# A change to a kernel

A Trainium2 kernel in raw Bass. Each change is traced through the code before it is run; then its result is given, and at the end why.

## The inputs

From the reference program:

~~~python
D_MODEL = 1024
BATCH = 1
SEQ = 512
DEPTH = 1
PLE_DIM = 256
HEAD_DIM = 64
A_Q_HEADS = 8
A_KV_HEADS = 2
A_GROUP = A_Q_HEADS // A_KV_HEADS
A_WINDOW = 128
B_HEADS = 8
B_PATTERNS = ((128, 1), (512, 4), (2048, 16))
N_HEADS_TOTAL = A_Q_HEADS + B_HEADS
A_Q = A_Q_HEADS * HEAD_DIM
A_KV = A_KV_HEADS * HEAD_DIM
B_W = B_HEADS * HEAD_DIM
D_IN = A_Q + 2 * A_KV + 3 * B_W
D_MIX = A_Q + B_W
D_FF = 2816
NUM_BUCKETS = 32
MAX_DISTANCE = 2048
BLOCK = 128
EPS = 1e-6
NEG_INF = -1e30
DEPTH_2 = 2
CTX_LEN = 256
GRID_W = 64
FOURIER_WIDTH = D_MODEL // 4
N_FOURIER_HEADS = 4
FOURIER_HEAD_DIM = FOURIER_WIDTH // N_FOURIER_HEADS
V_HEAD_DIM = 64
QK_NOPE_DIM = 64
QK_ROPE_DIM = 32
QK_HEAD_DIM = QK_NOPE_DIM + QK_ROPE_DIM
N_MLA_HEADS = (D_MODEL - FOURIER_WIDTH) // V_HEAD_DIM
MLA_WIDTH = N_MLA_HEADS * V_HEAD_DIM
Q_LORA_RANK = 384
KV_LORA_RANK = 128
MIX_WIDTH = FOURIER_WIDTH + MLA_WIDTH
IN_PROJ_WIDTH = FOURIER_WIDTH + Q_LORA_RANK + KV_LORA_RANK + QK_ROPE_DIM
def setup_inputs(seed=0):
    out = dict(first_inputs(seed))
    for name, value in second_inputs(seed + 1).items():
        if name != "x":
            out[name + "_2"] = value
    return out
def setup_inputs(seed=0):
    import zlib
    import numpy as np
    out = dict(_drawn_inputs(seed))
    spreads = {}
    factors = {'sinks': 8.0,
     'ffn2_pre_g': 2.878,
     'ffn2_post_g': 4.119,
     'ple_pre_g': 5.462,
     'ctx_2': 7.904,
     'c_ctx_2': 2.847,
     'b_ada_2': 3.662,
     'g_mix_2': 8.0,
     'b_fourier_2': 8.0,
     'g_q_a_2': 8.0,
     'w_q_b_2': 3.04,
     'g_kv_a_2': 8.0,
     'g_ffn_2': 8.0,
     'b_dw_2': 8.0,
     'g_final_2': 2.829}
    for name, (base, spread) in spreads.items():
        noise = np.random.default_rng([zlib.crc32(name.encode()), seed]).standard_normal(out[name].shape)
        drawn = base * np.exp(spread * noise) if base else spread * noise
        out[name] = __import__('jax').numpy.asarray(drawn.astype(out[name].dtype))
    for name, factor in factors.items():
        out[name] = (out[name] * factor).astype(out[name].dtype)
    return out
~~~

## The kernel

This version passes the check below. Parts that the changes do not touch are left out, as marked.

~~~python
from contextlib import ExitStack
import math
import numpy as np
import concourse.bass as bass
from concourse import mybir
F32 = mybir.dt.float32
F32R = mybir.dt.float32r
ALU = mybir.AluOpType
ACT = mybir.ActivationFunctionType
AX_X = mybir.AxisListType.X
P = 128
D = 1024
KD = D // P
# ... lines 14 to 16 left out
SLAB = 8 * P
RAW = 2
HL = 4
BODY = 4
HD = 64
N_BUCKETS = 32
NTAB = 640
NEG = -1e30
EPS = 1e-6
MLA_H, NOPE, ROPE = 12, 64, 32
MLA_SCALE = (NOPE + ROPE) ** -0.5
NMOD = 48
# ... lines 29 to 63 left out
    def __init__(self):
        self.at, self.n = {}, 0
# ... lines 66 to 68 left out
COLS = Cols()
# ... lines 70 to 78 left out
    def __init__(self, sem, primed=0):
        self.sem, self.n, self.primed = sem, primed, primed
    def span(self, units):
        s = Span(self.sem, self.n)
        self.n += units
        return s
class Span:
    def __init__(self, sem, base):
        self.sem, self.base = sem, base
    def wait(self, e, k):
        v = self.base + k + 1
        if not isinstance(v, int) or v > 0:
            e.wait_ge(self.sem, v)
# ... lines 92 to 121 left out
def build(nc, d):
    ctx = ExitStack()
    with ctx:
# ... lines 125 to 134 left out
        KB = 1024
        cols = sb("cols", [P, COLS.n])
# ... lines 137 to 139 left out
        mod = sb("mod", [P, 2, NMOD, 2])
        gains = sb("gains", [P, 2, 2, 2, KD])
        sinks = sb("sinks", [P, 16])
        rel = sb("rel", [N_BUCKETS + 1, 16])
# ... lines 144 to 149 left out
        cx = sb("cx", [P, KD, TC])
# ... lines 151 to 155 left out
        XN = place["next"]
        xnh = sb("xnh", [P, KD, TL], F32R)
        xnl = sb("xnl", [P, KD, TL], F32R)
        HM = place["next"]
# ... lines 160 to 170 left out
        nt = dict(sq=sb("nt_sq", [P, 4, TL], at=HM + 60 * KB), rstd=rstd, tmp=tmp)
        fsb = sb("fsb", [P, 4, TL], at=XN)
        pn_ffn = dict(sq=sb("pf_sq", [P, 4, TL], at=XN + 8 * KB), rstd=rstd, tmp=tmp)
# ... lines 174 to 180 left out
        onehot = sb("onehot", [N_BUCKETS + 1, 2, NTAB], at=HM)
# ... lines 182 to 193 left out
        sg = sb("sg", [P, KD, TL], at=HM)
# ... lines 195 to 197 left out
        q2 = sb("q2", [96, MLA_H, TL], at=HM)
# ... lines 199 to 216 left out
        yout = sb("yout", [P, KD, TL], at=XN)
        ps = ctx.enter_context(nc.psum_tensor("ps", [P, 8, TL], F32))
        def sem(name):
            return ctx.enter_context(nc.semaphore(name))
# ... lines 221 to 226 stand in the diff
        s_krope = sem("krope_spread")
        s_cload = sem("conditioning_loaded")
        s_block2 = sem("block2_loads")
        raw_full = [sem(f"raw_full{i}") for i in range(RAW)]
# ... lines 231 to 234 left out
        for name, primed in (
# ... lines 236 to 239 left out
                ("tmp", 0), ("xn_hi", 0), ("xn", 0), ("upd", 0), ("ev_a", 4), ("ev_d", 4),
                ("qst", 0), ("S", 0), ("mx", 0), ("negm", 0), ("exp", 0), ("es", 0), ("tot", 0), ("rinv", 0),
# ... lines 242 to 248 stand in the diff
            count[kind] += n
            return b
        def col(name, n=0):
            return cols[:, bass.ds(COLS.at[name] + n, 1)]
        hi_done, lo_done, used = r["slab_hi"].span(0), r["slab_lo"].span(0), r["slab_used"].span(0)
        def load(e, s0, i):
            lo_done.wait(e, s0 + BODY * i - RAW)
            e.dma_start(raw[:, s0 % RAW, :], d["ws"][bass.ds(s0 + BODY * i, 1)].rearrange("a p n -> (a p) n")) \
                .then_inc(raw_full[s0 % RAW], 16)
        def split_hi(e, s0, i=0):
            if isinstance(i, int) and s0 + BODY * i >= count["slabs"]:
                return
            e.wait_ge(raw_full[s0 % RAW], 16 * (s0 // RAW + 1) + 16 * (BODY // RAW) * i)
            used.wait(e, s0 + BODY * i - HL)
            e.activation(whi[:, s0 % HL, :], raw[:, s0 % RAW, :], ACT.Copy).then_inc(hi_done.sem, 1)
        def split_lo(e, s0, i=0):
            if isinstance(i, int) and s0 + BODY * i >= count["slabs"]:
                return
            hi_done.wait(e, s0 + BODY * i)
            e.tensor_tensor(wlo[:, s0 % HL, :], raw[:, s0 % RAW, :], whi[:, s0 % HL, :].bitcast(F32),
                            ALU.subtract).then_inc(lo_done.sem, 1)
        def slab(s0):
            return whi[:, s0 % HL, :], wlo[:, s0 % HL, :]
        def ring_act(e, base, n, evac=lambda j, i: None):
            def step(j, i):
                used.wait(e, base + BODY * i + j)
                evac(j, i)
                split_hi(e, base + j + HL, i)
            units(e, n, BODY, step)
        def ring_dve(e, base, n, evac=lambda j, i: None):
# ... lines 279 to 283 left out
        def ring_pe(e, base, n, mms):
            def step(j, i):
                lo_done.wait(e, base + BODY * i + j)
                mms(j, i, *slab(base + j)).then_inc(used.sem, 1)
            units(e, n, BODY, step)
# ... lines 289 to 294 left out
        def dense(e, out, w, acts, T, kb=KD, wait_k=None):
            for k in range(kb):
                if wait_k is not None:
                    wait_k(k)
                act = acts[k] if isinstance(acts, list) else tuple(a[:, k, 0:T] for a in acts)
                mm = mm3(e, out, blk(w, k), act, k == 0, k == kb - 1)
# ... lines 301 to 319 stand in the diff
                e.wait_ge(s_setup, 16 * self.LOADS)
            def pool(self, e):
                for n, (dst, v) in enumerate(((ones[:], 1.0), (rel[N_BUCKETS:N_BUCKETS + 1, :], 1.0), (eps[:, 0:1], EPS),
                                              (eps[:, 1:2], 4 * EPS))):
                    self.const.wait(e, n - 1)
                    e.memset(dst, v).then_inc(self.const.sem, 1)
                self.const.wait(e, 3)
                for ro in r.values():
                    if ro.primed:
# ... lines 329 to 349 stand in the diff
                e.wait_ge(s_tab, 32)
            def pe(self, e):
                self.wait(e)
                self.const.wait(e, 1)
                for m in range(2):
                    for c in range(2):
                        mm = e.matmul(ps[0:8, 2 * m + c, 0:320], rel[:, 8 * m:8 * m + 8],
                                      onehot[:, m, c * 320:(c + 1) * 320], start=True, stop=True)
                mm.then_inc(self.mm.sem, 1)
                self.tsb.wait(e, 0)
            def dve(self, e):
# ... lines 361 to 367 stand in the diff
                self.bank = bank
                self.srcs, self.ready, self.T, self.dim, self.t = srcs, ready, T, dim, t
                self.gain, self.shift, self.outs, self.plain = gain, shift, outs, plain
# ... lines 371 to 378 left out
            def act_squares(self, e, first=0, last=None):
                for n in range(first, self.n if last is None else last):
                    self.ready(e, n)
                    if n >= 4:
                        self.ss.wait(e, (n - 4) // 2)
                    e.activation(self.t["sq"][:, n % 4, 0:self.T], self.srcs[n], ACT.Square).then_inc(self.sq.sem, 1)
# ... lines 385 to 392 left out
            def pe_stats(self, e, first=0, last=None):
                for p in range(first, self.pairs if last is None else last):
                    if 2 * p + 1 < self.n:
                        self.acc.wait(e, p)
                    else:
                        self.sq.wait(e, 2 * p)
                    e.matmul(ps[:, self.bank, 0:self.T], ones[:], self.t["sq"][:, 2 * p % 4, 0:self.T], start=p == 0,
                             stop=p == self.pairs - 1, skip_group_check=True).then_inc(self.ss.sem, 1)
            def act_std(self, e, half=False):
                self.ss.wait(e, self.pairs - 1)
                f = 4.0 if half else 1.0
                e.activation(self.t["rstd"][:, 0:self.T], ps[:, self.bank, 0:self.T], ACT.Sqrt,
                             scale=f / self.dim, bias=eps[:, int(half):int(half) + 1]).then_inc(self.std.sem, 1)
            def dve_rstd(self, e):
                self.std.wait(e, 0)
                e.reciprocal(self.t["rstd"][:, 0:self.T], self.t["rstd"][:, 0:self.T]).then_inc(self.rs.sem, 1)
            def act_hi(self, e):
                for n in range(self.n):
                    self.tmp.wait(e, n)
                    e.activation(self.outs[0][:, n, 0:self.T], self.t["tmp"][:, n % 2, 0:self.T], ACT.Identity,
                                 bias=self.shift(n)).then_inc(self.hi.sem, 1)
            def dve_tiles(self, e):
                self.rs.wait(e, 0)
                def lo(n):
# ... lines 417 to 435 left out
        class Modulation:
            def __init__(self, l):
                self.l, self.first = l, take("ada", NMOD)
                self.prod, self.prod_d = r["prod"].span(NMOD), r["prod_d"].span(NMOD)
                self.acc = r["mod_acc"].span(2 * NMOD)
                self.mod, self.gain = r["mod"].span(1), r["gain"].span(4)
            def pool(self, e):
                setup.silu.wait(e, 0)
                def tile(j, i):
                    a = 2 * i + j
                    e.wait_ge(ada_full[j], 16 * (self.first // 2 + 1) + 16 * i)
                    self.acc.wait(e, 2 * a - 2)
                    e.tensor_tensor(prod[:], ada[:, j, :], silu_c[:, 0, :], ALU.mult).then_inc(self.prod.sem, 1)
                units(e, NMOD, 2, tile)
            def dve(self, e, a, slot):
                self.prod.wait(e, a)
                e.tensor_tensor(ada[:, slot, :], ada[:, slot, :], silu_c[:, 1, :], ALU.mult).then_inc(self.prod_d.sem, 1)
            def act(self, e, a, slot):
                for v, (done, p_) in enumerate(((self.prod, prod[:]), (self.prod_d, ada[:, slot, :]))):
                    done.wait(e, a)
                    e.activation(p_, p_, ACT.Copy, accum_out=mod[:, self.l, bass.ds(a, 1), v]).then_inc(self.acc.sem, 1)
            def finish(self, e):
                self.acc.wait(e, 2 * NMOD - 1)
                l, c = self.l, COLS.at[f"b_ada{self.l}"]
                e.tensor_tensor(mod[:, l], mod[:, l], cols[:, c:c + NMOD].unsqueeze(2).broadcast_to([P, NMOD, 2]),
                                ALU.add).then_inc(self.mod.sem, 1)
                self.mod.wait(e, 0)
                for st in range(2):
                    for w, (g0, g) in enumerate(((8, "g_mix"), (32, "g_ffn"))):
                        c = COLS.at[f"{g}{l}"]
                        e.scalar_tensor_tensor(out=gains[:, l, st, w, :], in0=mod[:, l, g0:g0 + KD, st], scalar=1.0,
                                               in1=cols[:, c:c + KD], op0=ALU.add, op1=ALU.mult) \
                            .then_inc(self.gain.sem, 1)
        class Tiles:
            def __init__(self, units_):
                self.units = units_
            def wait(self, e, n):
# ... lines 473 to 500 stand in the diff
                super().__init__()
                self.norm = Norm(srcs, ready, TL, D, t, gain)
                self.half, self.early, self.gain, self.next = half, early, gain, None
                self.upd = r["upd"].span(KD)
                on_dve, on_pool = r["x"].span(KD - len(self.POOL)), r["xp"].span(len(self.POOL))
                dve_tiles = [n for n in range(KD) if n not in self.POOL]
# ... lines 507 to 538 left out
        class GateUp(Phase):
            def __init__(self, T, xn, conv=None, mods=None):
# ... lines 541 to 548 left out
            def pe(self, e):
                T, acts = self.T, (xnh, xnl)
                def mms(j, i, hi, lo):
                    if j % 2 == 0:
                        self.h.wait(e, 2 * i + j // 2 - 2)
                    mm = dense(e, ps[:, j, 0:T], (hi, lo), acts, T,
                               wait_k=(lambda k: self.xn.wait(e, k)) if j == 0 else None)
                    return mm
# ... lines 557 to 592 left out
            def pool(self, e):
                if self.mods is not None:
                    self.mods.pool(e)
# ... lines 596 to 638 left out
        class Down(Phase):
            SH = KF // 2
            def __init__(self, T, gu, stream=None, gate=None, x_role=None):
# ... lines 642 to 657 left out
            def bank(self, n):
# ... lines 659 to 663 left out
            def pe(self, e):
                T = self.T
                def step(hf, b, j, i, k):
                    lo_done.wait(e, b + BODY * i + j)
                    if hf == 0:
                        self.gu.h_lo.wait(e, 2 * k + 1)
                    w = slab(b + j)
                    for kk in range(2):
                        act = tuple(h[:, bass.ds(2 * k + kk, 1), 0:T].rearrange("p a t -> p (a t)") for h in (hmh, hml))
                        for n in range(4):
# ... lines 674 to 679 stand in the diff
                    used.wait(e, b + BODY * i + j)
                    split_hi(e, b + j + HL, i)
                    if self.gate is None and hf == 1 and isinstance(k, int) and k == 0:
                        for n in range(4):
                            e.activation(fsb[:, n, :], ps[:, self.bank(n), :], ACT.Copy).then_inc(self.fsb.sem, 1)
                        self.post.norm.act_squares(e, 0, 4)
# ... lines 686 to 691 stand in the diff
                for n in range(4 * hf, 4 * hf + 4):
                    e.scalar_tensor_tensor(out=xs[:, n, 0:T], in0=ps[:, self.bank(n), 0:T], scalar=self.gate(n),
                                           in1=xs[:, n, 0:T], op0=ALU.mult, op1=ALU.add).then_inc(self.out.sem, 1)
            def dve(self, e):
                def step(hf, b, j, i, k):
                    used.wait(e, b + BODY * i + j)
                    a = self.mod_tile(hf, k)
                    if a is not None:
                        self.gu.mods.dve(e, a, a % 2)
                    split_lo(e, b + j + HL, i)
                    if self.gu.mods is not None and hf == 1 and isinstance(k, int) and k == 2:
# ... lines 703 to 714 stand in the diff
                    down.fsb.wait(e, n)
                else:
                    used.wait(e, down.base + 2 * Down.SH - 1)
            srcs = [fsb[:, n, :] if n < 4 else ps[:, n - 4, :] for n in range(KD)]
            down.post = PostNorm(srcs, f_ready, pn_ffn, lambda n: col(post_gain, n), True, 4)
# ... lines 720 to 730 stand in the diff
                self.cp_a, self.cp_d = r["cp_a"].span(n), r["cp_d"].span(n if dsplit else 0)
                self.qst, self.o = r["qst"].span(heads), r["o"].span(heads)
                if bias:
# ... lines 734 to 737 left out
            def cols_of(self, qt):
                t = self.tiles(qt)
                return t[0] * P, len(t) * P
# ... lines 741 to 747 stand in the diff
                    self.S.wait(e, self.tt * (h - 1) - 1)
                    self.qst.wait(e, h - 1)
                    src = self.q[0:self.dk, bass.ds(h + self.q0, 1), 0:T].rearrange("p a t -> p (a t)")
                    e.tensor_copy(self.qst_buf[0:self.dk, j, 0:T], src).then_inc(self.qst.sem, 1)
# ... lines 752 to 757 left out
            def pe(self, e):
                self.ready(e)
                def scores(b, j):
                    u, h, par, qt = self.unit(b, j)
                    self.exp.wait(e, u - 2)
                    if qt == 0:
                        self.qst.wait(e, h)
                        if self.bias:
                            e.wait_ge(strip_full[par], 16 * (self.strips0 + b + 1))
# ... lines 767 to 778 left out
                def turn(b, j):
                    u, h, par, qt = self.unit(b, j)
# ... lines 781 to 789 left out
                def pv(b, j):
                    u, h, par, qt = self.unit(b, j)
# ... lines 792 to 805 left out
            def dve(self, e):
                def rowmax(b, j):
                    u, h, par, qt = self.unit(b, j)
# ... lines 809 to 871 left out
            def __init__(self, mix, n, tt, outs, ready):
                super().__init__()
                self.mix, self.n, self.tt = mix, n, tt
                self.outs, self.ready = outs, ready
                self.mm, self.hi, self.out = r["mt_mm"].span(n), r["mt_hi"].span(n), r["mt"].span(n)
# ... lines 877 to 895 left out
        class InProj1(Phase):
            def __init__(self, xn):
                super().__init__()
                self.xn, self.qb = xn, setup.qb
                self.base = take("slabs", 18)
                self.a, self.v = r["ev_a"].span(18), r["ev_d"].span(18)
                self.vt = r["vt"].span(5)
# ... lines 903 to 941 left out
            def dve(self, e):
# ... lines 943 to 948 left out
                def values(c):
                    self.vt.wait(e, c)
                    src = ps[:, 4 + c % 2, :].rearrange("p (t c) -> p t c", c=P)
# ... lines 952 to 970 left out
        class OutProj(Phase):
            def __init__(self, T, acts, ready, stream=None, gate=None, x_role=None):
                super().__init__()
                self.T, self.acts, self.ready, self.stream, self.gate = T, acts, ready, stream, gate
                self.base = take("slabs", KD)
                self.out = r["ev_a"].span(KD) if gate is None else r[x_role].span(KD)
            def pe(self, e):
                self.ready(e)
                def mms(j, i, hi, lo):
# ... lines 980 to 987 stand in the diff
                    n = BODY * i + j
                    e.activation(f_hm[:, bass.ds(n, 1), :].rearrange("p a t -> p (a t)"), ps[:, j, :],
                                 ACT.Identity, bias=col("b_out", n)).then_inc(self.out.sem, 1)
                ring_act(e, self.base, KD, evac)
            def dve(self, e):
                if self.gate is None:
                    return ring_dve(e, self.base, KD)
                xs, T = self.stream
                def evac(j, i):
                    n = BODY * i + j
                    xa = xs[:, bass.ds(n, 1), 0:T].rearrange("p a t -> p (a t)")
# ... lines 999 to 1004 stand in the diff
                self.xn, self.mods = xn, mods
                self.base = take("slabs", 10)
                self.e = r["e"].span(6)
                self.sg, self.y = r["sg"].span(KD), r["y"].span(KD)
                self.p_hi, self.p_lo = r["p_hi"].span(1), r["p_lo"].span(1)
            def pe(self, e):
                def mms(j, i, hi, lo):
                    self.sg.wait(e, BODY * i + j - 4)
                    return dense(e, ps[:, j, :], (hi, lo), (xnh, xnl), TL,
                                 wait_k=(lambda k: self.xn.wait(e, k)) if j == 0 else None)
                ring_pe(e, self.base, KD, mms)
                self.p_lo.wait(e, 0)
                for s in range(2):
                    lo_done.wait(e, self.base + KD + s)
                    for n in range(4):
                        self.sg.wait(e, 4 + n)
# ... lines 1021 to 1026 left out
            def pool(self, e):
                self.mods.gain.wait(e, 3)
                for dst, src in ((cx, d["ctxT"]), (rope, d["rope"])):
                    e.dma_start(dst[:], src).then_inc(s_block2, 16)
                e.dma_start(p_raw[:], d["pT"]).then_inc(s_pload, 16)
            def act(self, e):
                def gate(j, i):
                    n = BODY * i + j
                    e.activation(sg[:, n, :], ps[:, j, :], ACT.Sigmoid).then_inc(self.sg.sem, 1)
# ... lines 1036 to 1055 left out
        class LatentIn(Phase):
            def __init__(self, T, xn, key0, rotate, full):
# ... lines 1058 to 1098 left out
            def dve(self, e):
                T = self.T
                for k in range(self.first, 7):
# ... lines 1102 to 1106 left out
                            e.tensor_tensor(finl[:, t, :], ps[:, t, 0:256], finh[:, t, :].bitcast(F32),
                                            ALU.subtract).then_inc(self.fin.sem, 1)
# ... lines 1109 to 1124 stand in the diff
            def __init__(self, l, T, inp, nq, nkv):
                super().__init__()
                self.l, self.T, self.tt, self.inp, self.nq, self.nkv = l, T, T // P, inp, nq, nkv
# ... lines 1128 to 1132 left out
            def pe(self, e):
                T, tt = self.T, self.tt
                self.inp.fin.wait(e, tt - 1)
                self.inp.kr.wait(e, 0)
# ... lines 1137 to 1184 left out
            def pool(self, e):
                self.nq.pool_adds(e)
                self.nkv.pool_adds(e)
# ... lines 1188 to 1210 left out
        class NormOnly(Phase):
            def __init__(self, norm):
                super().__init__()
                self.norm = norm
# ... lines 1215 to 1223 left out
        class QProj(Phase):
            def __init__(self, T, norm, rotate, four):
                super().__init__()
# ... lines 1227 to 1233 stand in the diff
                self.norm.out.wait(e, 2)
                self.four.four.wait(e, 1)
                for s in range(MLA_H // 2):
                    lo_done.wait(e, self.base + s)
                    for hh in range(2):
                        h = 2 * s + hh
# ... lines 1240 to 1246 stand in the diff
                    mm.then_inc(used.sem, 1)
            def act(self, e):
                T = self.T
                n = NOPE if self.rotate else NOPE + ROPE
                for s in range(MLA_H // 2):
                    used.wait(e, self.base + s)
                    for h in (2 * s, 2 * s + 1):
                        e.activation(q2[0:n, h, 0:T], ps[0:n, h % 4, 0:T], ACT.Copy).then_inc(self.a.sem, 1)
                    split_hi(e, self.base + s + HL)
            def dve(self, e):
                T = self.T
                for s in range(MLA_H // 2):
                    used.wait(e, self.base + s)
                    if self.rotate:
# ... lines 1261 to 1268 stand in the diff
                self.T, self.tt, self.norm, self.key0, self.after = T, T // P, norm, key0, after
                self.base = take("slabs", 2)
                n = MLA_H // 2 + self.tt
                self.vt = r["vt"].span(self.tt)
                self.a, self.v = r["ev_a"].span(n), r["ev_d"].span(n)
            def pe(self, e):
                T = self.T
                self.norm.out.wait(e, 0)
# ... lines 1277 to 1283 stand in the diff
                        self.a.wait(e, p_ - 4)
                        self.v.wait(e, p_ - 4)
                    mm = mm3(e, ps[:, p_ % 4, 0:T], blk(slab(self.base), p_), (cnh[:, 3, 0:T], cnl[:, 3, 0:T]), True, True)
# ... lines 1287 to 1292 stand in the diff
                    last = MLA_H // 2 + t - 2 if t >= 2 else (5 if t == 0 else 3)
                    self.a.wait(e, last)
                    self.v.wait(e, last)
                    act = tuple(c[:, 3, t * P:(t + 1) * P] for c in (cnh, cnl))
# ... lines 1297 to 1304 stand in the diff
                    if p_ == 4:
                        used.wait(e, self.base)
                    e.activation(k2[0:HD, 2 * p_, k0:k0 + T], ps[0:HD, p_ % 4, 0:T], ACT.Copy).then_inc(self.a.sem, 1)
                split_hi(e, self.base + HL)
                for t in range(self.tt):
# ... lines 1310 to 1315 stand in the diff
                else:
                    used.wait(e, self.base + 1)
            def dve(self, e):
                T, k0 = self.T, self.key0
                for p_ in range(MLA_H // 2):
                    if p_ == 0:
                        self.vt.wait(e, 0)
# ... lines 1323 to 1325 left out
                split_lo(e, self.base + HL)
                for t in range(self.tt):
# ... lines 1328 to 1333 stand in the diff
                self.norm = Norm([x[:, n, :] for n in range(KD)], ready, TL, D, nt, lambda n: col("g_final", n),
                                 plain=yout)
            def act(self, e):
                self.norm.act_squares(e)
                self.norm.act_std(e)
                for n in range(KD):
                    self.norm.out.wait(e, n)
                    e.dma_start(d["out"][:, n, :], yout[:, n, :]).then_inc(s_out, 16)
                e.wait_ge(s_out, 16 * KD)
            def pool(self, e):
                self.norm.pool_adds(e)
            def pe(self, e):
                self.norm.pe_stats(e)
# ... lines 1347 to 1357 stand in the diff
                               zero, (cnh[:, 3:4, :], cnl[:, 3:4, :]), bank=7)
            if full:
                nq = Norm([cq[:, c, 0:T] for c in range(3)], lambda e, n: inp.cq_ready(e, n), T, 3 * P, nt,
# ... lines 1361 to 1363 left out
                qp = QProj(T, nq, st == 0, four)
            else:
                nk = nkv()
                NormOnly(nk)
# ... lines 1368 to 1383 stand in the diff
                turn.out.wait(e, 5)
            role_x = ("x", "cx")[st]
            acts = [(xnh[:, k, 0:T], xnl[:, k, 0:T]) for k in range(2)] + \
# ... lines 1387 to 1414 stand in the diff
        post = PostNorm(f_tiles, after(outp.out), pn_hm, lambda n: col("attn_post_g", n), False)
        post, gu2 = ffn_block1(1, "ffn2_pre_g", "ffn2_post_g", after(post.out), post)
# ... lines 1417 to 1431 stand in the diff
        block = ctx.enter_context(nc.Block())
        @block.sync
        def _(e):
# ... lines 1435 to 1440 left out
            def ada_load(m, a, slot):
# ... lines 1442 to 1447 stand in the diff
                ada_load(g.mods, 1, 1)
                main(RAW + HL)
# ... lines 1450 to 1482 left out
def latent_slabs(i, l, st, full):
    T = (TL, TC)[st]
    w = i["w_in_2"][l]
    out = []
    kr = w[:, 768:800]
    swapped = np.concatenate([kr[:, 16:], kr[:, :16]], axis=1)
    kr = slabs_by_column(np.concatenate([kr, swapped, kr, swapped], axis=1))
# ... lines 1490 to 1501 left out
    kv = i["w_kv_b_2"][l].reshape(P, MLA_H, 2, HD)
# ... lines 1503 to 1506 left out
def weight_stream(i):
# ... lines 1508 to 1514 left out
    proj = i["w_ple_proj"][0].reshape(2, P, 2, 4, P).transpose(2, 1, 3, 0, 4).reshape(2, P, SLAB)
# ... lines 1516 to 1572 left out
~~~

## The check

Each version is built for the chip and then run in the instruction-level simulator with its race detector on. The run must end, and the outputs must be finite and agree with the reference within bounds. A version can fail by a data race, a semaphore race, a deadlock, NaN or inf, wrong values, a read of memory that it has not written, or a refusal by the build. The simulator fills memory that was never written with NaN and refuses most reads of bytes that still belong to an earlier tile.

## Change 1, to the kernel above

~~~diff
--- before.py
+++ after.py
@@ -221,6 +221,7 @@
         def role(name, primed=0):
             return Role(sem(name), primed)
         s_setup = sem("setup_loads")
+        x_full = [sem(f"x_full{c}") for c in range(KD // 2)]
         s_out = sem("output_stores")
         s_tab = sem("bias_table_stored")
         s_pload = sem("p_loaded")
@@ -242,7 +243,7 @@
                 ("PT", 0), ("cp_a", 0), ("cp_d", 0), ("pv", 0), ("o", 0),
                 ("mt_mm", 0), ("mt_hi", 0), ("mt", 0), ("fin_hi", 0), ("fin", 0), ("pq_hi", 0), ("pq", 0),
                 ("f_mm", 0), ("f_hi", 0), ("f", 0), ("four_hi", 0), ("four", 0), ("cq", 0), ("kr", 0),
-                ("rot", 0), ("vt", 0), ("p_hi", 0), ("p_lo", 0), ("e", 0), ("sg", 4), ("y", 0), ("qb", 0), ("yout", 0)):
+                ("rot", 0), ("q_add", 0), ("vt", 0), ("p_hi", 0), ("p_lo", 0), ("e", 0), ("sg", 4), ("y", 0), ("qb", 0), ("yout", 0)):
             r[name] = Role(sem(name), primed)
         def take(kind, n):
             b = count[kind]
@@ -301,19 +302,23 @@
             return mm
         phases = []
         class Phase:
+            guest = None
             def __init__(self):
                 phases.append(self)
             def pe(self, e): pass
             def act(self, e): pass
             def dve(self, e): pass
             def pool(self, e): pass
+        def load_x(e, c):
+            e.dma_start(x[:, 2 * c:2 * c + 2, :], d["xT"][:, 2 * c:2 * c + 2, :]).then_inc(x_full[c], 16)
         class Setup(Phase):
-            LOADS = 8
+            LOADS = 7
             def __init__(self):
                 super().__init__()
                 self.const = r["const"].span(4)
                 self.qb = r["qb"].span(1)
                 self.silu = r["silu_c"].span(1)
+                self.first = None
                 self.mm = r["tab_mm"].span(1)
                 self.tsb = r["tab_sb"].span(1)
             def wait(self, e):
@@ -329,21 +334,27 @@
                         e.sem_inc(ro.sem, ro.primed)
                 self.wait(e)
             def act(self, e):
-                for dst, src in ((cols[:], d["cols"]), (x[:], d["xT"]),
-                                 (onehot[:], d["onehot"]), (rel[0:N_BUCKETS, :], d["rel_bias"]),
+                for c in range(2):
+                    load_x(e, c)
+                for dst, src in ((cols[:], d["cols"]), (onehot[:], d["onehot"]), (rel[0:N_BUCKETS, :], d["rel_bias"]),
                                  (ident[:], d["ident"]), (flip[:], d["flip"]), (sinks[:, 0:8], d["sinks"].partition_broadcast(P)),
                                  (sinks[:, 8:16], d["no_sinks"].partition_broadcast(P))):
                     e.dma_start(dst, src).then_inc(s_setup, 16)
                 e.dma_start(silu_c[:], d["c"].partition_broadcast(P)).then_inc(s_cload, 16)
+                self.const.wait(e, 3)
+                self.first.act_squares(e, 0, 4)
                 self.wait(e)
-                self.const.wait(e, 3)
                 self.mm.wait(e, 0)
                 e.activation(tab[:], ps[0:8, 0:4, 0:NTAB // 2], ACT.Copy).then_inc(self.tsb.sem, 1)
                 self.tsb.wait(e, 0)
                 for m in range(2):
                     e.dma_start(d["tables"][m].rearrange("h (c x) -> h c x", c=2),
                                 tab[:, 2 * m:2 * m + 2, :]).then_inc(s_tab, 16)
-                for s in range(HL):
+                self.first.act_squares(e, 4)
+                for s in range(RAW):
+                    split_hi(e, s)
+            def act_rest(self, e):
+                for s in range(RAW, HL):
                     split_hi(e, s)
                 e.wait_ge(s_cload, 16)
                 e.activation(silu_c[:], silu_c[:], ACT.Silu).then_inc(self.silu.sem, 1)
@@ -361,7 +372,10 @@
                 self.wait(e)
                 b0 = COLS.at["b_in"]
                 e.tensor_scalar(qb8[:], cols[:, b0:b0 + 8], 0.125, None, ALU.mult).then_inc(self.qb.sem, 1)
-                for s in range(HL):
+                for s in range(RAW):
+                    split_lo(e, s)
+            def dve_rest(self, e):
+                for s in range(RAW, HL):
                     split_lo(e, s)
         class Norm:
             def __init__(self, srcs, ready, T, dim, t, gain=None, shift=None, outs=None, plain=None, bank=4):
@@ -473,28 +487,44 @@
                 sp, k = self.units[n]
                 sp.wait(e, k)
         class PreNorm(Phase):
-            def __init__(self, stream, ready, gain, shift, post=None, std_free=lambda e: None):
+            def __init__(self, stream, ready, gain, shift, post=None, std_free=lambda e: None, host=None, whole=False):
                 super().__init__()
                 xs, T = stream
-                self.norm = Norm([xs[:, n, 0:T] for n in range(KD)], ready, T, D, nt, gain, shift, (xnh, xnl))
-                self.out, self.pool_first = self.norm.out, 0
-                self.std_free = std_free
+                self.norm = Norm([xs[:, n, 0:T] for n in range(KD)], ready, T, D, pn_ffn if whole else nt, gain, shift,
+                                 (xnh, xnl))
+                self.out, self.pool_first, self.std_free = self.norm.out, 0, std_free
+                self.stats, self.tiles = host is None, not whole
                 if post is not None:
                     post.next, self.pool_first = self.norm, 2
+                if host is not None:
+                    self.host, host.guest = host, self.norm
             def act(self, e):
-                self.norm.act_squares(e)
-                self.std_free(e)
-                self.norm.act_std(e)
-                self.norm.act_hi(e)
+                if self is first_pre:
+                    self.norm.act_std(e)
+                elif self.stats:
+                    self.norm.act_squares(e)
+                    self.std_free(e)
+                    self.norm.act_std(e)
+                if self.tiles:
+                    self.norm.act_hi(e)
+                if self is first_pre:
+                    setup.act_rest(e)
             def pool(self, e):
                 for p in range(self.pool_first, KD // 2):
                     self.norm.acc.wait(e, p - 1)
                     self.norm.pool_add(e, p)
             def pe(self, e):
-                self.norm.pe_stats(e)
+                if self.stats:
+                    self.norm.pe_stats(e)
+                if not self.tiles:
+                    self.host.out.wait(e, KD - 1)
             def dve(self, e):
-                self.norm.dve_rstd(e)
-                self.norm.dve_tiles(e)
+                if self.stats:
+                    self.norm.dve_rstd(e)
+                if self.tiles:
+                    self.norm.dve_tiles(e)
+                if self is first_pre:
+                    setup.dve_rest(e)
         class PostNorm(Phase):
             POOL = (1, 3, 5)
             def __init__(self, srcs, ready, t, gain, half, early=0):
@@ -674,6 +704,12 @@
                             mm = mm3(e, ps[:, self.bank(4 * hf + n), 0:T], blk(w, kk * 4 + n), act,
                                      isinstance(k, int) and k == 0 and kk == 0, True)
                     mm.then_inc(used.sem, 1)
+                    if self.guest is not None and hf == 1 and isinstance(k, int):
+                        if k == 1:
+                            self.out.wait(e, 0)
+                            self.guest.pe_stats(e, 0, 2)
+                        elif k == 2:
+                            self.guest.pe_stats(e, 2)
                 self.halves(e, step)
             def act(self, e):
                 def step(hf, b, j, i, k):
@@ -686,6 +722,12 @@
                     a = self.mod_tile(hf, k)
                     if a is not None:
                         self.gu.mods.act(e, a, a % 2)
+                    if self.guest is not None and hf == 1 and isinstance(k, int):
+                        if k < 2:
+                            self.guest.act_squares(e, 4 * k, 4 * k + 4)
+                        else:
+                            self.guest.act_std(e)
+                            self.guest.act_hi(e)
                 self.halves(e, step)
             def update(self, e, hf):
                 xs, T = self.stream
@@ -703,12 +745,16 @@
                         self.gu.mods.finish(e)
                     if self.gate is not None and hf == 1 and isinstance(k, int) and k == 0:
                         self.update(e, 0)
+                    if self.guest is not None and hf == 1 and isinstance(k, int) and k == 2:
+                        self.guest.dve_rstd(e)
+                        self.guest.dve_tiles(e)
                 self.halves(e, step)
                 if self.gate is not None:
                     self.update(e, 1)
         def ffn_block1(l, pre_gain, post_gain, ready, post):
             pre = PreNorm((x, TL), ready, lambda n: col(pre_gain, n), lambda n: col("zero", n), post)
             gu = GateUp(TL, pre.out, mods=Modulation(l))
+            gu.pre = pre
             down = Down(TL, gu)
             def f_ready(e, n):
                 if n < 4:
@@ -720,11 +766,11 @@
             return down.post, gu
         class Attention(Phase):
             def __init__(self, heads, tt, tiles, q, k, v, qst, p, pt, mix, dk, scale, ready, q0=0, kslot=None,
-                         key0=0, vt0=0, mix0=0, bias=False, head0=0, dsplit=0, free=None):
+                         key0=0, vt0=0, mix0=0, bias=False, head0=0, dsplit=0, q_ready=None):
                 super().__init__()
                 self.heads, self.tt, self.tiles, self.q, self.k, self.v, self.qst_buf, self.p, self.pt, self.mix = heads, tt, tiles, q, k, v, qst, p, pt, mix
                 self.dk, self.scale, self.ready, self.q0, self.kslot, self.key0, self.vt0, self.mix0, self.bias, self.head0, self.dsplit = dk, scale, ready, q0, kslot, key0, vt0, mix0, bias, head0, dsplit
-                self.U = 2 * tt
+                self.U, self.q_ready = 2 * tt, q_ready
                 n = heads * tt
                 self.S, self.mx, self.negm, self.exp, self.rinv, self.PT, self.pv = (
                     r[name].span(n) for name in ("S", "mx", "negm", "exp", "rinv", "PT", "pv"))
@@ -741,7 +787,7 @@
             def s_ap(self, j, lo, n):
                 return ps[:, 2 * (j % 2):2 * (j % 2) + 2, :].rearrange("p a t -> p (a t)")[:, lo:lo + n]
             def pool(self, e):
-                self.ready(e)
+                self.q_ready(e)
                 T = self.tt * P
                 def stage(b, j):
                     h = 2 * b + j
@@ -980,8 +1026,17 @@
                     k = BODY * i + j
                     self.out.wait(e, k - 4)
                     return dense(e, ps[:, j, 0:self.T], (hi, lo), self.acts, self.T)
-                ring_pe(e, self.base, KD, mms)
+                if self.guest is None:
+                    return ring_pe(e, self.base, KD, mms)
+                for h in range(2):
+                    ring_pe(e, self.base + 4 * h, 4, lambda j, i, hi, lo: mms(j, h, hi, lo))
+                    self.guest.pe_stats(e, 2 * h, 2 * h + 2)
             def act(self, e):
+                if self.guest is not None:
+                    for h in range(2):
+                        self.guest.act_squares(e, 4 * h, 4 * h + 4)
+                        ring_act(e, self.base + 4 * h, 4)
+                    return self.guest.act_std(e)
                 if self.gate is not None:
                     return ring_act(e, self.base, KD)
                 def evac(j, i):
@@ -999,6 +1054,8 @@
                     e.scalar_tensor_tensor(out=xa, in0=ps[:, j, 0:T], scalar=self.gate(n), in1=xa, op0=ALU.mult,
                                            op1=ALU.add).then_inc(self.out.sem, 1)
                 ring_dve(e, self.base, KD, evac)
+                if self.guest is not None:
+                    self.guest.dve_rstd(e)
         class Embed(Phase):
             def __init__(self, xn, mods):
                 super().__init__()
@@ -1109,16 +1166,18 @@
                     split_lo(e, s + HL)
                 out = k2[64:96, 0, self.key0:self.key0 + T]
                 if self.rotate:
-                    rotary(e, out, 0, 0, T, self.rot, 0, self.kr)
+                    rotary(e, out, 0, 0, T, self.rot)
+                    rotary_add(e, out, 0, T, self.rot, 0, self.kr)
                 else:
                     e.tensor_copy(out, ps[64:96, 0, 0:T]).then_inc(self.kr.sem, 1)
             def pool(self, e):
                 self.kr.wait(e, 0)
                 src = k2[64:96, 0:1, self.key0:self.key0 + self.T].broadcast_to([32, MLA_H - 1, self.T])
                 e.dma_start(k2[64:96, 1:MLA_H, self.key0:self.key0 + self.T], src).then_inc(s_krope, 16)
-        def rotary(e, out, bank, slot, T, rot, n, done):
+        def rotary(e, out, bank, slot, T, rot):
             e.tensor_tensor(rt2[64:96, slot, 0:T], ps[96:128, bank, 0:T], rope[96:128, 0:T], ALU.mult).then_inc(rot.sem, 1)
             e.tensor_tensor(out, ps[64:96, bank, 0:T], rope[64:96, 0:T], ALU.mult).then_inc(rot.sem, 1)
+        def rotary_add(e, out, slot, T, rot, n, done):
             rot.wait(e, n + 1)
             e.tensor_tensor(out, out, rt2[64:96, slot, 0:T], ALU.add).then_inc(done.sem, 1)
         class Fourier(Phase):
@@ -1227,7 +1286,7 @@
                 self.T, self.norm, self.rotate, self.four = T, norm, rotate, four
                 self.base = take("slabs", MLA_H // 2)
                 self.a = r["ev_a"].span(MLA_H)
-                self.v = r["ev_d"].span(MLA_H if rotate else 0)
+                self.v = r["q_add"].span(MLA_H if rotate else 0)
                 self.rot = r["rot"].span(2 * MLA_H if rotate else 0)
             def pe(self, e):
                 T = self.T
@@ -1240,7 +1299,7 @@
                         if h >= 4:
                             self.a.wait(e, h - 4)
                             if self.rotate:
-                                self.v.wait(e, h - 4)
+                                self.rot.wait(e, 2 * (h - 4) + 1)
                         for k in range(3):
                             mm = mm3(e, ps[:, h % 4, 0:T], blk(slab(self.base + s), 3 * hh + k),
                                      (cnh[:, k, 0:T], cnl[:, k, 0:T]), k == 0, k == 2)
@@ -1261,8 +1320,11 @@
                         for h in (2 * s, 2 * s + 1):
                             if h >= 2:
                                 self.v.wait(e, h - 2)
-                            rotary(e, q2[64:96, h, 0:T], h % 4, h % 2, T, self.rot, 2 * h, self.v)
+                            rotary(e, q2[64:96, h, 0:T], h % 4, h % 2, T, self.rot)
                     split_lo(e, self.base + s + HL)
+            def pool(self, e):
+                for h in range(MLA_H if self.rotate else 0):
+                    rotary_add(e, q2[64:96, h, 0:self.T], h % 2, self.T, self.rot, 2 * h, self.v)
         class KVProj(Phase):
             def __init__(self, T, norm, key0, after=None):
                 super().__init__()
@@ -1277,7 +1339,7 @@
                 if self.after is not None:
                     self.after.a.wait(e, MLA_H - 1)
                     if self.after.rotate:
-                        self.after.v.wait(e, MLA_H - 1)
+                        self.after.rot.wait(e, 2 * MLA_H - 1)
                 lo_done.wait(e, self.base)
                 for p_ in range(MLA_H // 2):
                     if p_ >= 4:
@@ -1287,6 +1349,8 @@
                     if p_ == 3:
                         mm.then_inc(self.vt.sem, 1)
                 mm.then_inc(used.sem, 1)
+                if self.guest is not None:
+                    self.guest.pe_stats(e, 0, 2)
                 lo_done.wait(e, self.base + 1)
                 w = slab(self.base + 1)
                 for t in range(self.tt):
@@ -1297,8 +1361,12 @@
                     mm3(e, ps[:, 2 * (t % 2), :], act, tuple(a[:, 0:512] for a in w), True, True)
                     mm = mm3(e, ps[:, 2 * (t % 2) + 1, 0:256], act, tuple(a[:, 512:768] for a in w), True, True)
                     mm.then_inc(self.vt.sem if t < self.tt - 1 else used.sem, 1)
+                if self.guest is not None:
+                    self.guest.pe_stats(e, 2)
             def act(self, e):
                 T, k0 = self.T, self.key0
+                if self.guest is not None:
+                    self.guest.act_squares(e, 0, 4)
                 for p_ in range(MLA_H // 2):
                     if p_ == 0:
                         self.vt.wait(e, 0)
@@ -1310,6 +1378,9 @@
                     self.tile_ready(e, t)
                     e.activation(v2[:, k0 // P + t, 0:512], ps[:, 2 * (t % 2), :], ACT.Copy).then_inc(self.a.sem, 1)
                 split_hi(e, self.base + 1 + HL)
+                if self.guest is not None:
+                    self.guest.act_squares(e, 4)
+                    self.guest.act_std(e)
             def tile_ready(self, e, t):
                 if t < self.tt - 1:
                     self.vt.wait(e, t + 1)
@@ -1328,6 +1399,8 @@
                     self.tile_ready(e, t)
                     e.tensor_copy(v2[:, k0 // P + t, 512:768], ps[:, 2 * (t % 2) + 1, 0:256]).then_inc(self.v.sem, 1)
                 split_lo(e, self.base + 1 + HL)
+                if self.guest is not None:
+                    self.guest.dve_rstd(e)
         class Final(Phase):
             def __init__(self, ready):
                 super().__init__()
@@ -1347,11 +1420,11 @@
             def dve(self, e):
                 self.norm.dve_rstd(e)
                 self.norm.dve_plain(e)
-        def latent_mixer(l, st, x_ready, std_free=lambda e: None):
+        def latent_mixer(l, st, x_ready, std_free=lambda e: None, host=None, whole=False):
             T, xs, key0 = ((TL, x, 0), (TC, cx, TL))[st]
             full = st == 0 or l == 0
             pre = PreNorm((xs, T), x_ready, lambda n: gains[:, l, st, 0, n:n + 1], lambda n: mod[:, l, n, st:st + 1],
-                          None, std_free)
+                          None, std_free, host, whole)
             inp = LatentIn(T, pre.out, key0, st == 0, full)
             zero = lambda n: col("zero", n)
             nkv = lambda: Norm([cq[:, 3, 0:T]], lambda e, n: inp.cq_ready(e, 3), T, P, nt2, lambda n: col(f"g_kv{l}", n),
@@ -1368,16 +1441,21 @@
                 qp = None
             kv = KVProj(T, nk, key0, qp)
             if not full:
-                return None
+                return kv
             spread = inp.spread + 1
+            def q_ready(e):
+                qp.a.wait(e, MLA_H - 1)
+                if qp.rotate:
+                    qp.v.wait(e, MLA_H - 1)
             def ready(e):
+                q_ready(e)
                 kv.a.wait(e, MLA_H // 2 + kv.tt - 1)
                 kv.v.wait(e, MLA_H // 2 + kv.tt - 1)
                 e.wait_ge(s_krope, 16 * spread)
             keys = (lambda qt: list(range(6))) if st == 0 else (lambda qt: [0, 1])
             att = Attention(MLA_H, T // P, keys, q2, k2, v2, qst2, p2, pt2, mix2, 96, MLA_SCALE, ready,
                             kslot=lambda b, par: 2 * b + par, key0=0 if st == 0 else TL, vt0=0 if st == 0 else 4,
-                            dsplit=512 if st == 0 else 0)
+                            dsplit=512 if st == 0 else 0, q_ready=q_ready)
             turn = MixTurn(mix2, 6, T // P, (m2h, m2l), lambda e: att.o.wait(e, MLA_H - 1))
             def mixed(e):
                 four.four.wait(e, 1)
@@ -1387,28 +1465,35 @@
                 [(m2h[:, k, 0:T], m2l[:, k, 0:T]) for k in range(6)]
             out = OutProj(T, acts, mixed, (xs, T), lambda n: mod[:, l, bass.ds(16 + n, 1), st],
                           role_x)
-            return out.out
-        def latent_ffn(l, st, x_done):
+            return out
+        def latent_ffn(l, st, x_done, host=None, whole=False):
             T, xs = ((TL, x), (TC, cx))[st]
             pre = PreNorm((xs, T), lambda e, n: x_done.wait(e, n), lambda n: gains[:, l, st, 1, n:n + 1],
-                          lambda n: mod[:, l, 24 + n, st:st + 1])
+                          lambda n: mod[:, l, 24 + n, st:st + 1],
+                          None, lambda e: None, host, whole)
             gu = GateUp(T, pre.out, conv=l)
             down = Down(T, gu, (xs, T), lambda n: mod[:, l, 40 + n, st:st + 1], ("x", "cx")[st])
-            return down.out
+            return down
         setup = Setup()
         tables_view = d["tables"]
         strips_view = bass.AP(tables_view.tensor, 0, [[NTAB, 16], [1, P], [1, TL]])
         after = lambda sp: (lambda e, n: sp.wait(e, n))
-        post, gu1 = ffn_block1(0, "ffn1_pre_g", "ffn1_post_g", lambda e, n: e.wait_ge(s_setup, 16 * Setup.LOADS), None)
+        post, gu1 = ffn_block1(0, "ffn1_pre_g", "ffn1_post_g", lambda e, n: e.wait_ge(x_full[n // 2], 16), None)
+        first_pre = gu1.pre
+        setup.first = first_pre.norm
         pre = PreNorm((x, TL), after(post.out), lambda n: col("attn_pre_g", n), lambda n: col("zero", n), post)
         proj = InProj1(pre.out)
+        def q_ready(e):
+            proj.a.wait(e, 7)
+            proj.v.wait(e, 7)
         def qkv_ready(e):
             proj.a.wait(e, 12)
             proj.v.wait(e, 17)
         att_a = Attention(8, 4, lambda qt: [qt - 1, qt] if qt else [0], q1, k1, v1, qst1, p1, pt1, mix1, HD, 1.0,
-                          qkv_ready, kslot=lambda b, par: b, bias=True)
+                          qkv_ready, kslot=lambda b, par: b, bias=True, q_ready=q_ready)
         att_b = Attention(8, 4, lambda qt: list(range(qt + 1)), q1, k1, v1, qst1, p1, pt1, mix1, HD, 1.0,
-                          qkv_ready, q0=8, kslot=lambda b, par: 4 + 2 * b + par, mix0=512, bias=True, head0=8)
+                          qkv_ready, q0=8, kslot=lambda b, par: 4 + 2 * b + par, mix0=512, bias=True, head0=8,
+                          q_ready=q_ready)
         turn1 = MixTurn(mix1, 8, 4, (m1h, m1l), lambda e: att_b.o.wait(e, 7))
         outp = OutProj(TL, (m1h, m1l), lambda e: turn1.out.wait(e, 7))
         f_tiles = [f_hm[:, n, :] for n in range(KD)]
@@ -1417,15 +1502,14 @@
         pre = PreNorm((x, TL), after(post.out), lambda n: col("ple_pre_g", n), lambda n: col("zero", n), post)
         emb = Embed(pre.out, gu2.mods)
         post = PostNorm(f_tiles, after(emb.y), pn_hm, lambda n: col("ple_post_g", n), False)
-        x_now = post.out
-        c1 = latent_mixer(0, 1, lambda e, n: e.wait_ge(s_block2, 32), lambda e: post.out.wait(e, KD - 1))
-        x_mix = latent_mixer(0, 0, after(x_now))
-        x_now = latent_ffn(0, 0, x_mix)
-        c2 = latent_ffn(0, 1, c1)
-        latent_mixer(1, 1, after(c2))
-        x_mix = latent_mixer(1, 0, after(x_now))
-        x_now = latent_ffn(1, 0, x_mix)
-        Final(after(x_now))
+        c_mix = latent_mixer(0, 1, lambda e, n: e.wait_ge(s_block2, 32), lambda e: post.out.wait(e, KD - 1))
+        x_mix = latent_mixer(0, 0, after(post.out), host=c_mix)
+        c_ffn = latent_ffn(0, 1, c_mix.out, host=x_mix)
+        x_ffn = latent_ffn(0, 0, x_mix.out, host=c_ffn, whole=True)
+        c_kv = latent_mixer(1, 1, after(c_ffn.out), host=x_ffn, whole=True)
+        x_mix = latent_mixer(1, 0, after(x_ffn.out), host=c_kv)
+        x_last = latent_ffn(1, 0, x_mix.out)
+        Final(after(x_last.out))
         assert count["ada"] == 2 * NMOD, count
         take("slabs", HL)
         assert count["slabs"] == d["n_slabs"], count
@@ -1442,6 +1526,8 @@
                 m.acc.wait(e, 2 * a - 3)
                 e.dma_start(ada[:, slot, :], d["wa"][bass.ds(m.first + a, 1)].rearrange("a p n -> (a p) n")) \
                     .then_inc(ada_full[slot], 16)
+            for c in range(2, 4):
+                load_x(e, c)
             for g in (gu1, gu2):
                 main(g.base - at)
                 ada_load(g.mods, 0, 0)
~~~

### Trace

1. Hunks in order.
- Four `x_full` semaphores and the role `q_add` are new.
- `Phase.guest` and `load_x` are added. Setup's `LOADS` drops to 7, and its ACT and DVE work is split into `act`/`act_rest` and `dve`/`dve_rest`.
- `PreNorm` gains `host` and `whole`. A hosted norm's statistics (bank 4, `nt` or `pn_ffn`) run inside the host.
- `Down` runs guest work at half 1, k = 0, 1, 2. `OutProj` runs it in two halves of 4 slabs, and `KVProj` around its slabs.
- `Attention.pool` waits on `q_ready`.
- `rotary` is split, and in `QProj` its add moves to Pool.
- The latent phases are reordered so that the context FFN comes before the x FFN. The sync queue loads x chunks 2 and 3.

2. Setup counts. The listed loads are cols, onehot, rel, ident, flip and two sinks: 7, so 16·7 = 112 matches `LOADS = 7`. x arrives as chunks 0, 1 (ACT) and 2, 3 (sync), each 16 on its own semaphore. The reader is `e.wait_ge(x_full[n // 2], 16)`, so squares 0 and 1 wait on chunk 0, and 6 and 7 on chunk 3. DVE reads x only after `self.rs.wait`, which follows std, ss, acc and the squares on all 8 tiles.

3. Can Setup deadlock? ACT issues squares 0..3 (n < 4, no ss wait), then waits for the setup loads and `mm`, copies `tab`, and takes squares 4..7 with ss waits 0,0,1,1. PE issues the table matmuls and waits for `tsb`, which ACT raises before square 4. PE then enters `pe_stats`, whose acc comes from Pool after its Setup waits. None of these need DVE's `split_lo`, which waits on a later ACT `split_hi`. Slabs 0 and 1 are split in Setup, and 2 and 3 in `act_rest`; slab 2's load needs lo_done of slab 0, which exists by then. No cycle.

4. Does the later `s_tab` wait expose `tab`? The wait now ends `act_rest`, so the table DMA may still read `tab` while squares 4..7, the std and `act_hi` run. The std goes to `rstd`, hi goes to `xnh`, and the squares go to HM + 60 KiB. The address of `tab` is left out. GateUp's ACT work follows `act_rest` in order. Silu also moves there, but `Modulation.pool` waits `setup.silu`.

5. OutProj as host, h = 0. PE runs slabs 0..3 and then pairs 0 and 1. ACT has already written squares 0..3 and then serves used 0..3, splitting slabs 4..7. For h = 1, squares 4..7 wait on ss 0 and 1, which PE gives right after its first half. PE's slabs 4..7 are already split, and pairs 2 and 3 close. Pool reaches `PreNorm.pool` freely because OutProj has no pool work. `mms(j, h, hi, lo)` is called while h still holds its value, so k = 4h + j. Bank 4 is outside OutProj's banks 0..3, and `mixed` waits `turn.out` 5 before any of this.

6. Can the later `act_hi` overwrite `xnh[0..1]` while OutProj reads them as acts? ACT's two `ring_act` calls wait for used of all 8 slabs, and `pe_stats` 2..3 follow the last slab on PE, so the std also implies those reads ended. DVE's xnl writes come after rs.

7. Down as host. KF is 22, since 2816/128 = 22, so SH = 11. `f_ready` shows that half 0 sits in banks 4..7 and half 1 in 0..3. The existing integer tests at k == 0 and k == 2 in half 1 indicate that those trips are unrolled; `halves` itself is left out.
- k = 0: ACT writes squares 0..3, and DVE runs `update(e, 0)`, which drains banks 4..7.
- k = 1: PE waits `self.out.wait(e, 0)`. That is the read of bank 4, so the stats may start there. ACT writes squares 4..7 against ss 0 and 1.
- k = 2: PE raises `used` before pairs 2 and 3. ACT has already issued `split_hi` before `act_std`, so DVE's `split_lo` is met before `dve_rstd`. The tiles then alternate between tmp and hi.
Slabs up to k = 6 are split by then, so PE at most stalls.

8. Aliasing under `whole`. `pf_sq` is 4·512·4 = 8 KiB at XN + 8 KiB, and xnh is 16 KiB at XN, so sq covers xnh tiles 4..7. The last sq read is PE's pair 3; `act_std` waits `pairs - 1` before `act_hi` writes there. The earlier readers of xnh are the host's GateUp matmuls, which precede the Down slabs ACT has waited on. The next GateUp's banks are protected by `self.host.out.wait(e, KD - 1)`.

9. KVProj as host (c_kv, T = 256, tt = 2). Its matmuls use banks 0..3 and its guest uses bank 4. Squares 0..3 come first; PE's pairs 0 and 1 follow the key slab; ACT does 4..7 after its own copies; pairs 2 and 3 follow the value slab. The a and v copies that the value slab waits for precede squares 4..7. `nt` is free: `nkv` is on `nt2` and bank 7, and c_kv's hosted `PreNorm` (on `pn_ffn`, with the same `rstd` and `tmp`) is done inside x_ffn's `Down`.

10. Span order. Each guest Norm is constructed right after its host's norms, and no other Norm falls between, so sq, acc, ss, std and rs increments keep span order. The FFN reordering keeps the kind of each slab run; whether the two streams share the stream's bytes lies in left-out `weight_stream` lines. Both are built for the same layer `l`.

11. Rotary on Pool. The operands q2 and rt2 are SBUF at partitions 64..96, legal for GpSimd. `rot.wait(e, 2h + 1)` covers both DVE products. rt2 slot h%2 is reused only after `self.v.wait(e, h - 2)`. For h = 4 PE waits rot 1, both PSUM reads of head 0; KVProj waits rot 23. Pool's own later read of q2 waits `qp.v` 11, as the skill on consecutive Pool instructions asks.

12. Early staging. The block-1 queries appear to be the first 8 slabs, matching `cols[:, b0:b0 + 8]` in `qb8`, so a 7 and v 7 cover them. What qst1 and qst2 overlay is left out, so a clash with xn or cnh cannot be shown or excluded. PE still takes the full `ready` before scores.

13. Forecast: no printed line gives a failure. The riskiest access is the guest's bank 4 write inside Down, closed by `self.out.wait(e, 0)`. The remaining doubt is the early qst staging and HM + 60 KiB squares over unseen placements; a fault there would most likely be a race. Expected: it passes.

Verdict before the run: it passes the check (chance of passing: 73 in 100).

### Result

The version passed the check.

## Why change 1 passed

A near version failed with a data race:

~~~text
PsumBankConflict: PSUM bank conflict (core 0): DVE READ(ps) and the earlier PE WRITE(ps) both use PSUM bank 0, partitions 0-31, and nothing orders them: the earlier instruction is PE instruction #8154 and engine DVE is only synchronized with PE instructions through #8130.
Prior Instruction I-6231 :  PE Matmult out=[dt.float32@ps_set:[[4096, 128], [1, 512]]] in=[dt.float32r@xnh_67_set+3584:[[4096, 128], [1, 512]], dt.float32r@wlo_65_set+3968:[[4096, 128], [1, 128]]] start_tensor_calc=False stop_tensor_calc=True tile_size=(128, 128) tile_position=(0, 0)  update:S[slab_used]++1
[cut]
~~~

From that version to this one:

~~~diff
--- before.py
+++ after.py
@@ -498,5 +498,5 @@
                     post.next, self.pool_first = self.norm, 2
                 if host is not None:
-                    host.guest = self.norm
+                    self.host, host.guest = host, self.norm
             def act(self, e):
                 if self is first_pre:
@@ -517,4 +517,6 @@
                 if self.stats:
                     self.norm.pe_stats(e)
+                if not self.tiles:
+                    self.host.out.wait(e, KD - 1)
             def dve(self, e):
                 if self.stats:
~~~

With `whole=True` the guest's statistics and tiles run inside the host's `Down`, so the guest's `PreNorm` leaves PE no matmul. DVE issues `self.guest.dve_tiles(e)` in half 1 at k = 2, before the closing `self.update(e, 1)`. The next phase's wait on `self.xn` can therefore pass while that update has yet to read its banks. Formerly `dve_rstd` and `dve_tiles` stood after `update(e, 1)` in DVE's order, so the `xn` wait covered those reads.

The line that closes it is `self.host.out.wait(e, KD - 1)`: the eighth `out` increment completes the last update read.

The near version lacked that line and the stored `self.host`. Its PE writer reads `xnh` at +3584, which is tile 7 (7·512), 512 wide, and increments `slab_used`. That fits the last matmul of the first x `GateUp` slab after the context `Down`. DVE knew PE through #8130; #8154 is 24 later, which fits one `dense` of 8 tiles with three matmuls each. The DVE reader is likely `update(e, 1)`; the message does not name its line, and `bank` is left out.

The rule comes from the message and from the PSUM page: two engines on one bank and quadrant need ordering.

On a chip. No chip run of this version is shown, and a pass in the simulator leaves that open.

The trace in hindsight. The forecast was right. Step 8 decided it, quoting `self.host.out.wait(e, KD - 1)` as the guard of the next GateUp's banks, though without tracing that `xn` no longer implies the update.

Step 13 ranked "the guest's bank 4 write inside Down" riskiest; the near run's conflict was bank 0, closed by the step 8 line.

Step 5: "before any of this" is false: `self.ready(e)` stands in `pe` only, and ACT's squares do not wait on it.

Step 7: "`f_ready` shows that half 0 sits in banks 4..7" is false: the printed `srcs` line shows only half 1, in banks 0..3; `bank` is left out.

Steps 4, 10 and 12 also rested on left-out lines. The pass settles, for the simulator only, the `qst` staging and the squares at HM + 60 KiB.

To carry over. When a norm's work moves ahead of its host's last PSUM reads on the same engine, check whether the next phase's PE wait still implies those reads; if not, look for a wait on the host's final output count.
